# A change to a kernel

A Trainium2 kernel in Tile. Each change is traced through the code before it is run; then its result is given, and at the end why.

## The inputs

From the reference program:

~~~python
D_MODEL = 2048
BATCH = 1
SEQ = 256
DEPTH = 1
D_MIX = D_MODEL
D_RG = D_MIX // 2
D_S5 = D_MIX - D_RG
RG_HEADS = 16
RG_HEAD_DIM = D_RG // RG_HEADS
RG_CONV_W = 4
RG_C = 8.0
S5_GROUP = 16
S5_GROUPS = D_S5 // S5_GROUP
S5_STATE = 64
DT_MIN = 1e-3
DT_MAX = 1e-1
D_FF = 3 * D_MODEL
FFN_CONV_W = 3
EPS = 1e-6
D_IN = 2 * D_RG + D_S5
kernel_name = "hymba_style_rglru_s5_convffn_block"
_first_inputs = setup_inputs
_narrow_inputs = setup_inputs
~~~

The reference program's inputs, by name, type and shape:

~~~text
x: float32 [1, 256, 2048]
norm1_g: float32 [1, 2048]
w_in: float32 [1, 2048, 3072]
rg_conv_w: float32 [1, 4, 1024]
rg_conv_b: float32 [1, 1024]
rg_wa: float32 [1, 16, 64, 64]
rg_ba: float32 [1, 1024]
rg_wi: float32 [1, 16, 64, 64]
rg_bi: float32 [1, 1024]
rg_lambda: float32 [1, 1024]
s5_log_dt: float32 [1, 64]
s5_a_re: float32 [1, 64, 64]
s5_a_im: float32 [1, 64, 64]
s5_b_re: float32 [1, 64, 64, 16]
s5_b_im: float32 [1, 64, 64, 16]
s5_c_re: float32 [1, 64, 16, 64]
s5_c_im: float32 [1, 64, 16, 64]
s5_d: float32 [1, 1024]
s5_w_glu: float32 [1, 1024, 1024]
s5_b_glu: float32 [1, 1024]
out_norm_rg_g: float32 [1, 1024]
out_norm_s5_g: float32 [1, 1024]
w_out: float32 [1, 2048, 2048]
norm2_g: float32 [1, 2048]
ffn_w_up: float32 [1, 2048, 12288]
ffn_conv_w: float32 [1, 3, 12288]
ffn_conv_b: float32 [1, 12288]
ffn_w_down: float32 [1, 6144, 2048]
final_norm_g: float32 [2048]
~~~

## The kernel

This version passes the check below.

~~~python
import math
from contextlib import ExitStack
import concourse.bass as bass
import concourse.tile as tile
from concourse import mybir
from concourse._compat import with_exitstack
F32 = mybir.dt.float32
F32R = mybir.dt.float32r
I32 = mybir.dt.int32
AF = mybir.ActivationFunctionType
ALU = mybir.AluOpType
P = 128
D = 2048
T = 256
DH = 1024
FF = 6144
EPS = 1e-6
KX = D // P
KH = DH // P
KF = FF // P
NST = 32
BL = 4
NB = T // BL
NX, NY = 8, 8
KC = 8
ORDER = """
U0 U1 U2 P0 U3 P1 U4 P2 U5 P3 B0 X0 T0 U6 P4 T1 U7 P5 T2
S0 P6 S1 P7 B1 K0 S2 N0 T3 S3 K1 S4 Y0 N1 T4 S5 K2 S6 Y1 N2 T5 S7 K3
G0 Y2 N3 T6 G1 K4 G2 Y3 N4 T7 G3 K5 G4 F0 Y4 N5 G5 F1 K6 G6 F2 Y5 N6 G7 F3 K7
W0 W1 R0 E0 Y6 N7 E1 Z0 W2 E2 Z1 W3 E3 Y7 Z2 W4 E4 Z3 W5 E5 F4 Z4 W6 E6 F5 Z5 W7 E7 F6 Z6
W8 E8 W9 E9 W10 E10 W11 E11 W12 E12 W13 E13 W14 E14 W15 E15 F7 Z7
L0 L1 L2 L3 L4 L5 L6 L7 Q0 V0 V1 V2 V3 V4 V5 V6 V7 V8 V9 V10 V11 V12 V13 V14 V15
"""
HEAD = (0, 1, 16, 2)
XV = (1, 3)
HEAD_LOADS = "a0 b0 c0 d0 x1 w1 p w2 x2 w3 x3 w4 w5 w6 w7"
MAGIC = 12582912.0
LOG2E = 1.4426950408889634
LN2_HI = 0.693359375
LN2_LO = -2.12194440054690583e-4
PI = math.pi
def _top(v, bits):
    e = math.floor(math.log2(abs(v))) + 1
    q = 2.0 ** (bits - e)
    return math.trunc(v * q) / q
PI_A = _top(PI, 11)
PI_B = _top(PI - PI_A, 11)
PI_C = PI - PI_A - PI_B
_COLS = [
    ("g1", KX), ("g2", KX), ("gf", KX),
    ("rcw", 4 * KH), ("rcb", KH), ("rba", KH), ("rbi", KH),
    ("s5d", KH), ("bglu", KH), ("grg", KH), ("gs5", KH),
    ("fcw", 3 * 2 * KF), ("fcb", 2 * KF),
    ("logdt", NST), ("lam", KH), ("are", NST), ("aim", NST),
    ("step", NX + NY), ("ident", P),
]
COL = {}
_n = 0
for _name, _w in _COLS:
    COL[_name] = (_n, _w)
    _n += _w
NCOL = _n
@with_exitstack
def block_kernel(ctx, tc, a, out):
    nc = tc.nc
    V, S, G, PE = nc.vector, nc.scalar, nc.gpsimd, nc.tensor
    cpool = ctx.enter_context(tc.tile_pool(name="cpool", bufs=1))
    wpool = ctx.enter_context(tc.tile_pool(name="wpool", bufs=3))
    work = ctx.enter_context(tc.tile_pool(name="work", bufs=2))
    psm = ctx.enter_context(tc.tile_pool(name="psm", bufs=4, space=bass.MemoryType.PSUM))
    ps1 = ctx.enter_context(tc.tile_pool(name="ps1", bufs=1, space=bass.MemoryType.PSUM))
    par = cpool.tile([P, NCOL], F32, name="par")
    S.dma_start(par[:, :KX], a["par"][:, :KX])
    def col(name, i=0, n=1):
        o = COL[name][0] + i
        return par[:, o:o + n]
    ident = col("ident", 0, P)
    ones = cpool.tile([P, P], F32, name="ones")
    G.memset(ones, 1.0)
    eps_t = cpool.tile([P, 1], F32, name="eps_t")
    G.memset(eps_t, EPS)
    hpi_t = cpool.tile([P, 1], F32, name="hpi_t")
    G.memset(hpi_t, PI / 2)
    ADD = V
    WIDE = "FDAWVL"
    WB = 2
    PB = 2
    TB = 3
    WARM = 12
    CUT, CUT_END = 4, 3
    PRI = 400
    U2E = nc.sync
    def keep(tag, shape=(P, T), dt=F32):
        return cpool.tile(list(shape), dt, tag=tag, name=tag)
    last_fn = []
    def fn(out, src, func, **kw):
        ins = S.activation(out, src, func, **kw).ins
        if last_fn:
            tc.add_manual_dep(ins, last_fn[0].name, mybir.DependencyInfo(
                mybir.DependencyClass.NoSync, mybir.DependencyReason.DATA), reason="table order")
        last_fn[:] = [ins]
    due = []
    def later(n, fn):
        due.append([n, fn])
    def flush(all_=False):
        for d in list(due):
            d[0] -= 1
            if d[0] <= 0 or all_:
                due.remove(d)
                d[1]()
    def load(src, ot, kc):
        raw = wpool.tile([P, KC, P], F32, tag="raw", name="raw", bufs=4)
        nc.sync.dma_start(raw, src[ot, kc])
        return raw
    def w_parts():
        wh = wpool.tile([P, KC, P], F32R, tag="wh", name="wh")
        wl = wpool.tile([P, KC, P], F32R, tag="wl", name="wl")
        return wh, wl
    pieces = [1]
    def part(raw, wh, wl, k=slice(0, KC)):
        S.copy(wh[:, k, :], raw[:, k, :])
        n = (k.stop - k.start) // pieces[0]
        for i in range(k.start, k.stop, n):
            V.tensor_tensor(wl[:, i:i + n, :], raw[:, i:i + n, :], wh[:, i:i + n, :].bitcast(F32), ALU.subtract)
    def step(ps, wide, wh, wl, kk, x, first, last):
        if wide:
            PE.matmul(ps, lhsT=wh[:, kk, :], rhs=x, start=first, stop=False)
        else:
            PE.matmul(ps[:, 0, :], lhsT=wh[:, kk, :], rhs=x[:, 0, :], start=first, stop=False)
            PE.matmul(ps[:, 0, :], lhsT=wh[:, kk, :], rhs=x[:, 1, :], start=False, stop=False)
        PE.matmul(ps[:, 0, :], lhsT=wl[:, kk, :], rhs=x[:, 0, :], start=False, stop=last)
    def total(ps, wide):
        if not wide:
            return ps[:, 0, :]
        t = work.tile([P, T], F32, tag="t", name="t")
        S.copy(t, ps[:, 1, :])
        V.tensor_tensor(t, t, ps[:, 0, :], ALU.add)
        return t
    def product(src, ot, kcs, xs, wide=False):
        ps = psm.tile([P, 2, T], F32, tag="main", name="ps")
        n = len(kcs) * KC
        j = 0
        for kc in kcs:
            raw = load(src, ot, kc)
            wh, wl = w_parts()
            part(raw, wh, wl)
            for kk in range(KC):
                step(ps, wide, wh, wl, kk, xs[j], j == 0, j == n - 1)
                j += 1
        flush()
        return ps
    def split(pool, tag, src, gcol, e=None, **kw):
        x = pool.tile([P, 2, T], F32R, tag=tag, name="sp", **kw)
        h, l = x[:, 0, :], x[:, 1, :]
        if gcol is None:
            S.copy(h, src)
            V.tensor_tensor(l, src, h.bitcast(F32), ALU.subtract)
        else:
            if e is V:
                V.tensor_scalar(h, src, gcol, None, ALU.mult)
            else:
                S.activation(h, src, AF.Copy, scale=gcol)
            V.scalar_tensor_tensor(l, src, gcol, h.bitcast(F32), ALU.mult, ALU.subtract)
        return x
    def rstd(parts_, dim, tag):
        ss = ps1.tile([P, 2], F32, tag="tp", name="ss")
        for h in range(2):
            for i, acc in enumerate(parts_):
                PE.matmul(ss[:, h:h + 1], lhsT=acc[:, P * h:P * h + P], rhs=ones[:, 0:1],
                          start=(i == 0), stop=(i == len(parts_) - 1))
        s = work.tile([P, 2], F32, tag="rs", name="rs")
        fn(s, ss, AF.Sqrt, bias=eps_t, scale=1.0 / dim)
        V.reciprocal(s, s)
        b = ps1.tile([P, T], F32, tag="tp", name="rb")
        for h in range(2):
            PE.matmul(b[:, P * h:P * h + P], lhsT=s[:, h:h + 1].to_broadcast([P, P]), rhs=ident, start=True, stop=True)
        r = keep(tag)
        S.copy(r, b)
        return b, r
    def rstd_direct(acc, dim, tag):
        ss = ps1.tile([P, T], F32, tag="tp", name="ss")
        PE.matmul(ss, lhsT=ones, rhs=acc, start=True, stop=True)
        r = keep(tag)
        fn(r, ss, AF.Sqrt, bias=eps_t, scale=1.0 / dim)
        V.reciprocal(r, r)
        return r
    def add_sq(acc, src, first):
        if first:
            S.activation(acc, src, AF.Square)
        else:
            q = work.tile([P, T], F32, tag="sq", name="sq", bufs=3)
            S.activation(q, src, AF.Square)
            G.tensor_tensor(acc, acc, q, ALU.add)
    fn(work.tile([P, 1], F32, tag="rs", name="sqrt_set"), eps_t, AF.Sqrt)
    wz = ps1.tile([P, P], F32, tag="y", name="wz")
    for _ in range(WARM):
        PE.matmul(wz, lhsT=ones, rhs=ones, start=True, stop=True)
    xq, xs = [], []
    raw0 = {}
    for name in HEAD_LOADS.split():
        if name == "p":
            nc.sync.dma_start(par[:, KX:], a["par"][:, KX:])
            continue
        i, (o, n) = int(name[1:]), {"x": (0, 4), "w": (0, 8), "a": (0, 2), "b": (2, 2), "c": (0, 4), "d": (4, 4)}[name[0]]
        if name[0] in "xab":
            if o == 0:
                xq.append(keep(f"xq{i}", (P, 4, T)))
            nc.sync.dma_start(xq[i][:, o:o + n, :], a["xT"][:, 4 * i + o:4 * i + o + n, :])
        else:
            if o == 0:
                raw0[i] = wpool.tile([P, KC, P], F32, tag="raw", name="raw", bufs=4)
            nc.sync.dma_start(raw0[i][:, o:o + n, :], a["w_in"][HEAD[i % len(HEAD)], i // len(HEAD), :, o:o + n, :])
    def x_split(k):
        xs.append(split(cpool, f"x{k}", xq[k // 4][:, k % 4, :], col("g1", k), V if k in XV else S))
    with ExitStack() as ph:
        mix = ph.enter_context(tc.tile_pool(name="mix", bufs=1))
        mw = ph.enter_context(tc.tile_pool(name="mw", bufs=2))
        early = {c: psm.tile([P, 2, T], F32, tag="main", name="ps") for c in HEAD}
        acc1 = mix.tile([P, 4, T], F32, tag="e4", name="acc1")
        for i in range(2 * len(HEAD)):
            kc, ci = divmod(i, len(HEAD))
            ps = early[HEAD[ci]]
            wh, wl = w_parts()
            n = KC // 2 if ci == 0 else KC
            for r in range(0, KC, n):
                ks = range(KC * kc + r, KC * kc + r + n)
                if ci == 0:
                    x_split(ks[0])
                part(raw0[i], wh, wl, slice(r, r + n))
                if ci == 0:
                    for k in ks[1:]:
                        x_split(k)
                    t = ks[0] // 4
                    q = mix.tile([P, 4, T], F32, tag=("tau", "q4")[t % 2], name="q") if t else acc1
                    S.activation(q, xq[t], AF.Square)
                    if t:
                        (V if t == 3 else G).tensor_tensor(acc1, acc1, q, ALU.add)
                for k in ks:
                    step(ps, "A" in WIDE, wh, wl, k % KC, xs[k], k == 0, k == KX - 1)
        with tc.high_priority(offset=PRI):
            for n in (2, 1):
                V.tensor_tensor(acc1[:, :n, :], acc1[:, :n, :], acc1[:, n:2 * n, :], ALU.add)
            rstd1 = rstd_direct(acc1[:, 0, :], D, "rstd1")
        pieces[0] = CUT
        ahead = tc.high_priority(offset=PRI)
        ahead.__enter__()
        room = [mw.tile([P, 2 * T], F32, tag=t, name="room", bufs=WB) for t in ("wa", "wb", "wx", "wa", "wb", "wx")]
        places = {}
        def tl(n, nm, dt=F32):
            if nm in ("r4", "m4sp", "m8sp"):
                return mix.tile([P, n], dt, name=nm)
            if nm not in places:
                i = len(places)
                places[nm] = room[i // 12][:, 40 * (i % 12):40 * (i % 12) + 40]
            t = places[nm][:, :n]
            return t if dt == F32 else t.bitcast(dt)
        def stt(e, out, x, c, y, op0, op1):
            if e is V:
                V.scalar_tensor_tensor(out, x, c, y, op0, op1)
            else:
                t = tl(NST + KH, "between")[:, :out.shape[1]]
                G.tensor_scalar(t, x, c, None, op0)
                G.tensor_tensor(out, t, y, op1)
        def exp_parts(e, x, n, tag):
            def part_(nm, dt=F32):
                return tl(NST + KH, tag + nm, dt)[:, :n]
            xc, kf, f, p = (part_(nm) for nm in ("x", "k", "f", "p"))
            k1, k2 = (part_(nm) for nm in ("k1", "k2"))
            i1, i2 = (part_(nm, I32) for nm in ("i1", "i2"))
            f2, f4, pa, pb_, pc_ = (part_(nm) for nm in ("f2", "f4", "a", "b", "c"))
            e.tensor_scalar(xc, x, 120.0, -180.0, ALU.min, ALU.max)
            e.tensor_scalar(kf, xc, LOG2E, MAGIC, ALU.mult, ALU.add)
            e.tensor_scalar(kf, kf, MAGIC, None, ALU.subtract)
            stt(e, f, kf, -LN2_HI, xc, ALU.mult, ALU.add)
            stt(e, f, kf, -LN2_LO, f, ALU.mult, ALU.add)
            e.tensor_tensor(f2, f, f, ALU.mult)
            e.tensor_scalar(p, f, 1.0 / 5040, 1.0 / 720, ALU.mult, ALU.add)
            e.tensor_scalar(pa, f, 1.0 / 120, 1.0 / 24, ALU.mult, ALU.add)
            e.tensor_scalar(pb_, f, 1.0 / 6, 0.5, ALU.mult, ALU.add)
            stt(e, pc_, f2, 1.0 / 40320, p, ALU.mult, ALU.add)
            e.tensor_tensor(f4, f2, f2, ALU.mult)
            e.tensor_tensor(pa, pa, f2, ALU.mult)
            e.tensor_tensor(p, pc_, f4, ALU.mult)
            e.tensor_tensor(pa, pa, pb_, ALU.add)
            e.tensor_tensor(p, p, pa, ALU.add)
            e.tensor_tensor(p, p, f2, ALU.mult)
            e.tensor_tensor(p, p, f, ALU.add)
            e.tensor_scalar(k1, kf, 0.5, MAGIC, ALU.mult, ALU.add)
            e.tensor_scalar(k1, k1, MAGIC, None, ALU.subtract)
            e.tensor_tensor(k2, kf, k1, ALU.subtract)
            for kk, ii in ((k1, i1), (k2, i2)):
                e.tensor_scalar(kk, kk, -127.0, 127.0, ALU.max, ALU.add)
                e.tensor_scalar(ii, kk, 8388608.0, None, ALU.mult)
            return p, i1.bitcast(F32), i2.bitcast(F32)
        nE = NST + KH
        lamc = col("lam", 0, KH)
        e_in = tl(nE, "e_in")
        V.tensor_copy(e_in[:, 0:NST], col("logdt", 0, NST))
        V.tensor_scalar(e_in[:, NST:nE], lamc, -1.0, None, ALU.mult)
        V.tensor_tensor(e_in[:, NST:nE], e_in[:, NST:nE], lamc, ALU.min)
        p0, s0, s1 = exp_parts(G, e_in, nE, "d")
        ex = tl(nE, "ex")
        stt(G, ex, p0, 1.0, s0, ALU.add, ALU.mult)
        G.tensor_tensor(ex, ex, s1, ALU.mult)
        dt = ex[:, 0:NST]
        wexp = ex[:, NST:nE]
        are, aim = col("are", 0, NST), col("aim", 0, NST)
        xre, th = tl(NST, "xre"), tl(NST, "th")
        G.tensor_tensor(xre, are, dt, ALU.mult)
        G.tensor_tensor(th, aim, dt, ALU.mult)
        kt = tl(NST, "kt")
        G.tensor_scalar(kt, th, 1.0 / (2 * PI), MAGIC, ALU.mult, ALU.add)
        G.tensor_scalar(kt, kt, MAGIC, 2.0, ALU.subtract, ALU.mult)
        for c in (PI_A, PI_B, PI_C):
            stt(G, th, kt, -c, th, ALU.mult, ALU.add)
        G.tensor_scalar(th, th, 3.1415925, -3.1415925, ALU.min, ALU.max)
        sn, sh = tl(NST, "sn"), tl(NST, "sh")
        fn(sn, th, AF.Sin)
        fn(sh, th, AF.Sin, scale=0.5)
        hi, lo, turn, thq = tl(NST, "hi"), tl(NST, "lo"), tl(NST, "turn"), tl(NST, "thq")
        G.tensor_copy(thq.rearrange("p (c g h) -> p c g h", g=2, h=2), th.rearrange("p (c h g) -> p c g h", g=2, h=2))
        G.tensor_scalar(turn, thq, BL / (2 * PI), None, ALU.mult)
        G.tensor_scalar(hi, thq, BL / (2 * PI), 6144.0, ALU.mult, ALU.add)
        G.tensor_scalar(hi, hi, 6144.0, None, ALU.subtract)
        stt(G, lo, hi, -PI_A * 2 / BL, thq, ALU.mult, ALU.add)
        stt(G, lo, hi, -PI_B * 2 / BL, lo, ALU.mult, ALU.add)
        stt(G, lo, hi, -PI_C * 2 / BL, lo, ALU.mult, ALU.add)
        G.tensor_scalar(lo, lo, BL / (2 * PI), None, ALU.mult)
        xc, xs_ = (mix.tile([P, NST, NX + NY], F32, name=t) for t in ("xc", "xs"))
        q, n = xs_, xc
        steps = col("step", 0, NX + NY).unsqueeze(1).to_broadcast([P, NST, NX + NY])
        def wide(v):
            return v.unsqueeze(2).to_broadcast([P, NST, NX + NY])
        V.tensor_tensor(n, wide(turn), steps, ALU.mult)
        V.tensor_scalar(n, n, MAGIC, None, ALU.add)
        V.tensor_scalar(n, n, MAGIC, None, ALU.subtract)
        V.tensor_tensor(q, wide(hi), steps, ALU.mult)
        V.tensor_tensor(q, q, n, ALU.subtract)
        V.tensor_tensor(n, wide(lo), steps, ALU.mult)
        V.tensor_tensor(q, q, n, ALU.add)
        V.tensor_scalar(q, q, 0.5, -0.5, ALU.min, ALU.max)
        S.activation(n, q, AF.Abs)
        def sines():
            fn(xs_, q, AF.Sin, scale=6.283185)
            fn(xc, n, AF.Sin, scale=-6.283185, bias=hpi_t)
        pr, r0, r1 = exp_parts(V, xre, NST, "r")
        rad, em1, sc = tl(NST, "rad"), tl(NST, "em1"), tl(NST, "sc")
        V.scalar_tensor_tensor(rad, pr, 1.0, r0, ALU.add, ALU.mult)
        V.tensor_tensor(rad, rad, r1, ALU.mult)
        V.tensor_tensor(em1, pr, r0, ALU.mult)
        V.tensor_tensor(em1, em1, r1, ALU.mult)
        V.tensor_tensor(sc, r0, r1, ALU.mult)
        V.scalar_tensor_tensor(em1, sc, -1.0, em1, ALU.add, ALU.add)
        r4, rr = tl(NST, "r4"), tl(NST, "rr")
        V.tensor_tensor(rr, rad, rad, ALU.mult)
        rr = rr.rearrange("p (c h g) -> p c g h", g=2, h=2)
        V.tensor_tensor(r4.rearrange("p (c g h) -> p c g h", g=2, h=2), rr, rr, ALU.mult)
        cm1, cs = tl(NST, "cm1"), tl(NST, "cs")
        V.scalar_tensor_tensor(cm1, sh, -2.0, sh, ALU.mult, ALU.mult)
        V.tensor_scalar(cs, cm1, 1.0, None, ALU.add)
        are_, aim_ = (mix.tile([P, BL - 1, NST], F32, name=t) for t in ("ar", "ai"))
        (ar3, ar2, abr), (ai3, ai2, mim) = ([t[:, e, :] for e in range(BL - 1)] for t in (are_, aim_))
        mre, t1, t2 = tl(NST, "mre"), tl(NST, "t1"), tl(NST, "t2")
        V.tensor_tensor(mre, em1, cs, ALU.mult)
        V.tensor_tensor(mre, mre, cm1, ALU.add)
        V.tensor_tensor(mim, rad, sn, ALU.mult)
        V.tensor_tensor(abr, rad, cs, ALU.mult)
        den = tl(NST, "den")
        V.tensor_tensor(den, are, are, ALU.mult)
        V.tensor_tensor(t1, aim, aim, ALU.mult)
        V.tensor_tensor(den, den, t1, ALU.add)
        V.reciprocal(den, den)
        def times(ore, oim, xre_, xim_, yre, yim, t):
            V.tensor_tensor(ore, xre_, yre, ALU.mult)
            V.tensor_tensor(t[0], xim_, yim, ALU.mult)
            V.tensor_tensor(oim, xre_, yim, ALU.mult)
            V.tensor_tensor(t[1], xim_, yre, ALU.mult)
            V.tensor_tensor(ore, ore, t[0], ALU.subtract)
            V.tensor_tensor(oim, oim, t[1], ALU.add)
        times(ar2, ai2, abr, mim, abr, mim, (t1, t2))
        times(ar3, ai3, ar2, ai2, abr, mim, (t1, t2))
        fr, fi, nfr, ft = (mix.tile([P, BL, NST], F32, name=t) for t in ("fr", "fi", "nfr", "ft"))
        fre, fim = fr[:, BL - 1, :], fi[:, BL - 1, :]
        V.tensor_tensor(fre, mre, are, ALU.mult)
        V.tensor_tensor(t1, mim, aim, ALU.mult)
        V.tensor_tensor(fre, fre, t1, ALU.add)
        V.tensor_tensor(fre, fre, den, ALU.mult)
        V.tensor_tensor(fim, mim, are, ALU.mult)
        V.tensor_tensor(t2, mre, aim, ALU.mult)
        V.tensor_tensor(fim, fim, t2, ALU.subtract)
        V.tensor_tensor(fim, fim, den, ALU.mult)
        times(fr[:, :BL - 1, :], fi[:, :BL - 1, :], are_, aim_,
              *(v.unsqueeze(1).to_broadcast([P, BL - 1, NST]) for v in (fre, fim)),
              (nfr[:, :BL - 1, :], ft[:, :BL - 1, :]))
        V.tensor_scalar(nfr, fr, -1.0, None, ALU.mult)
        ahead.__exit__(None, None, None)
        pads = []
        for i in range(PB):
            shapes = ("bp", [P, 2, 4, 32]), ("cp", [P, BL, 2, 4, 32]), ("cb", [P, BL - 1, P]), ("dec", [P, 4, NB])
            pads.append([mix.tile(sh, F32, name=f"{t}{i}") for t, sh in shapes])
            for t in pads[i]:
                G.memset(t, 0.0)
        def s5_tables(c):
            sn_t = mw.tile([P, 4, NB], F32, tag="sn_t", name="sn_t", bufs=TB)
            cs_t = mw.tile([P, 4, NB], F32, tag="cs_t", name="cs_t", bufs=TB)
            t4 = slice(4 * c, 4 * c + 4)
            xc_, xs4 = (v[:, t4, :NX].unsqueeze(3).to_broadcast([P, 4, NX, NY]) for v in (xc, xs_))
            yc_, ys4 = (v[:, t4, NX:].unsqueeze(2).to_broadcast([P, 4, NX, NY]) for v in (xc, xs_))
            for o, f, g, op in ((cs_t, xc_, xs4, ALU.subtract), (sn_t, xs4, xc_, ALU.add)):
                m = mw.tile([P, 4, NB], F32, tag="tm", name="tm", bufs=1)
                G.tensor_tensor(o.rearrange("p s (a b) -> p s a b", a=NX), f, yc_, ALU.mult)
                G.tensor_tensor(m.rearrange("p s (a b) -> p s a b", a=NX), g, ys4, ALU.mult)
                G.tensor_tensor(o, o, m, op)
            return cs_t, sn_t
        def s5_mats(c):
            pk = mw.tile([P, 2, 2, 4, 16], F32, tag="pk", name="pk")
            bp, cp, cbs, dec = pads[c % PB]
            nc.sync.dma_start(pk, a["s5p"][c, :, :256])
            nc.sync.dma_start(cp[:, BL - 1], a["s5p"][c, :, 256:])
            bre, bim, cre, cim = (pk[:, k // 2, k % 2] for k in range(4))
            st4 = slice(4 * c, 4 * c + 4)
            S.copy(dec[:, :, 1:], r4[:, st4].unsqueeze(2).to_broadcast([P, 4, NB - 1]))
            ball = mw.tile([P, 2, 4, 16, BL], F32, tag="ball", name="ball", bufs=1)
            sh = [P, 4, BL, 16]
            fr4, fi4, nf4 = (f[:, :, st4].rearrange("p k i -> p i k").unsqueeze(3).to_broadcast(sh) for f in (fr, fi, nfr))
            br4, bi4 = (b.unsqueeze(2).to_broadcast(sh) for b in (bre, bim))
            for m, (f1, x1, x2_) in enumerate(((fr4, br4, bi4), (nf4, bi4, br4))):
                m1, m2 = (mw.tile(sh, F32, tag=t, name=t, bufs=1) for t in ("m1", "m2"))
                G.tensor_tensor(m1, x1, f1, ALU.mult)
                G.tensor_tensor(m2, x2_, fi4, ALU.mult)
                G.tensor_tensor(ball[:, m].rearrange("p i c k -> p i k c"), m1, m2, ALU.subtract)
            sh = [P, BL - 1, 4, 16]
            ar4, ai4 = (v[:, :, st4].unsqueeze(3).to_broadcast(sh) for v in (are_, aim_))
            cr4, ci4 = (v.unsqueeze(1).to_broadcast(sh) for v in (cre, cim))
            for m, (x1, x2_, op) in enumerate(((cr4, ci4, ALU.subtract), (ci4, cr4, ALU.add))):
                m1, m2 = (mw.tile(sh, F32, tag=t, name=t, bufs=1) for t in ("m1", "m2"))
                G.tensor_tensor(m1, x1, ar4, ALU.mult)
                G.tensor_tensor(m2, x2_, ai4, ALU.mult)
                for h in range(2):
                    rp = slice(64 * h, 64 * h + 64)
                    G.tensor_tensor(cp[rp, :BL - 1, m, :, 16 * h:16 * h + 16], m1[rp], m2[rp], op)
            for h in range(2):
                rp = slice(64 * h, 64 * h + 64)
                S.copy(bp[rp, :, :, 16 * h:16 * h + 16], ball[rp, :, :, :, BL - 1])
            tp = ps1.tile([P, 2, 2, P], F32, tag="tp", name="tp")
            for m in range(2):
                for h in range(2):
                    PE.transpose(tp[:, m, h, :], ball[:, m, 2 * h:2 * h + 2].rearrange("p g c k -> p (g c k)"), ident)
            bt = mw.tile([P, 2, 2, P], F32, tag="bt", name="bt")
            S.copy(bt, tp)
            cb = ps1.tile([P, BL - 1, 32], F32, tag="tp", name="cb")
            for m in range(2):
                for i in range(4):
                    PE.matmul(cb[32 * i:32 * i + 32], lhsT=bp[:, m, i, :], rhs=cp[:, 1:, m, i, :],
                              start=m == 0, stop=m == 1)
            for i in range(4):
                rp = slice(32 * i, 32 * i + 32)
                S.copy(cbs[rp, :, rp], cb[rp])
            u4 = mw.tile([P, 2, 2, NB], F32, tag="u4", name="u4")
            for i in range(4):
                for m in range(2):
                    r, g = 32 * i + 16 * m, 64 * (i % 2)
                    U2E.dma_start(u4[g:g + 64, i // 2, m, :], us[c][r:r + 16])
            return bt, u4, dec, cbs, cp
        def s5_scan(c, cs_t, sn_t, bt, u4, dec):
            bk = ps1.tile([P, 2, 2 * T], F32, tag="bu", name="bu")
            for m in range(2):
                for h in range(2):
                    o = NB * (2 * m + h)
                    for g in range(2):
                        for hd in range(2):
                            rows, cols = slice(64 * g, 64 * g + 64), slice(64 * hd, 64 * hd + 64)
                            PE.matmul(bk[cols, g, o:o + NB], lhsT=bt[rows, m, h, cols], rhs=u4[rows, h, hd, :],
                                      start=True, stop=True)
            wa, wb, wx = (mw.tile([P, 2, 4, NB], F32, tag=t, name=t, bufs=WB) for t in ("wa", "wb", "wx"))
            v = bk[:, :, :T].rearrange("p g (m x) -> p g m x", m=2)
            for w, t in ((wa, cs_t), (wb, sn_t)):
                V.tensor_tensor(w.rearrange("p m (g h) t -> p g m (h t)", g=2), v,
                                t.rearrange("p (g h) t -> p g (h t)", g=2).unsqueeze(2).to_broadcast([P, 2, 2, 2 * NB]),
                                ALU.mult)
            V.tensor_tensor(wa[:, 0], wa[:, 0], wb[:, 1], ALU.subtract)
            V.tensor_tensor(wa[:, 1], wa[:, 1], wb[:, 0], ALU.add)
            for m in range(2):
                w = wa[:, m].rearrange("p s t -> p (s t)")
                V.tensor_tensor_scan(w, dec.rearrange("p s t -> p (s t)"), w, 0.0, ALU.mult, ALU.add)
            for w, t in ((wx, cs_t), (wb, sn_t)):
                V.tensor_tensor(w.rearrange("p m s t -> p m (s t)"), wa.rearrange("p m s t -> p m (s t)"),
                                t.rearrange("p s t -> p (s t)").unsqueeze(1).to_broadcast([P, 2, 4 * NB]), ALU.mult)
            V.tensor_tensor(wx[:, 0], wx[:, 0], wb[:, 1], ALU.add)
            V.tensor_tensor(wx[:, 1], wx[:, 1], wb[:, 0], ALU.subtract)
            return wx
        def s5_out(c, x, cbs, cp):
            uc = us[c]
            y = ps1.tile([P, BL, NB], F32, tag="y", name="y")
            tiles = [(i, slice(32 * i, 32 * i + 32), 2 * (i % 2) + i // 2) for i in range(4)]
            for m in range(2):
                for i, rows, s in tiles:
                    PE.matmul(y[rows, BL - 1, :], lhsT=cp[:, BL - 1, m, i, :], rhs=x[:, m, s, :],
                              start=m == 0, stop=m == 1)
            for d in range(BL - 1):
                PE.matmul(y[:, d:BL - 1, :], lhsT=cbs[:, BL - 2 - d, :], rhs=uc[:, :BL - 1 - d, :],
                          start=d == 0, stop=False)
            for j in range(BL - 1):
                for m in range(2):
                    for i, rows, s in tiles:
                        PE.matmul(y[rows, j, 1:], lhsT=cp[:, BL - 2 - j, m, i, :], rhs=x[:, m, s, :NB - 1],
                                  start=False, stop=j == BL - 2 and m == 1)
            V.scalar_tensor_tensor(uc, uc, col("s5d", c), y, ALU.mult, ALU.add)
        sps, sp2, spp = tl(KH, "sps"), tl(KH, "sp2"), tl(KH, "spp")
        V.tensor_scalar(sp2, wexp, 2.0, None, ALU.add)
        V.reciprocal(sp2, sp2)
        V.tensor_tensor(sps, wexp, sp2, ALU.mult)
        V.tensor_tensor(sp2, sps, sps, ALU.mult)
        V.tensor_scalar(spp, sp2, 1.0 / 17, None, ALU.mult)
        for m in (15, 13, 11, 9, 7, 5, 3):
            V.scalar_tensor_tensor(spp, spp, 1.0 / m, sp2, ALU.add, ALU.mult)
        V.scalar_tensor_tensor(spp, spp, 1.0, sps, ALU.add, ALU.mult)
        m4sp = tl(KH, "m4sp")
        V.tensor_scalar(m4sp, lamc, -1.0, 0.0, ALU.mult, ALU.max)
        V.scalar_tensor_tensor(m4sp, spp, 2.0, m4sp, ALU.mult, ALU.add)
        V.tensor_scalar(m4sp, m4sp, -4.0, None, ALU.mult)
        m8sp = tl(KH, "m8sp")
        V.tensor_scalar(m8sp, m4sp, 2.0, None, ALU.mult)
        us, tabs, mats, outs = {}, {}, {}, {}
        taus, convs, gates = {}, {}, {}
        yr, zs, ys, tops, x2 = {}, {}, {}, {}, {}
        xr, xq2 = [], []
        rs = {}
        aa = [keep(f"xq{2 + i}", (P, 4, T)) for i in range(2)]
        bu = [keep(f"xq{i}", (P, 4, T)) for i in range(2)]
        acc_rg, acc_s5 = (mix.tile([P, T], F32, tag="acc", name=n, bufs=2) for n in ("acc_rg", "acc_s5"))
        acc2 = keep("accx")
        def w_in_col(o):
            wide = "A" in WIDE
            return total(early[o] if o in early else product(a["w_in"], o, (0, 1), xs, wide), wide)
        def rg_u(j):
            if j == CUT_END:
                pieces[0] = 1
            ps = w_in_col(j)
            u = work.tile([P, T], F32, tag="u", name="u")
            V.tensor_tensor(u, ps, rstd1, ALU.mult)
            cv = mw.tile([P, T], F32, tag="rcv", name="rcv", bufs=3)
            S.activation(cv, u, AF.Identity, bias=col("rcb", j), scale=col("rcw", 3 * KH + j))
            for d in (1, 2, 3):
                V.scalar_tensor_tensor(cv[:, d:], u[:, :T - d], col("rcw", (3 - d) * KH + j), cv[:, d:],
                                       ALU.mult, ALU.add)
            rw = mw.tile([P, 2, P], F32, tag="rw", name="rw")
            nc.sync.dma_start(rw, a["rgw"][j])
            convs[j] = cv, rw
        def rg_gates(j):
            cv, rw = convs[j]
            if j % 4 == 0:
                taus[j // 4] = mix.tile([P, 4, T], F32, tag="tau", name="tau")
            tau = taus[j // 4]
            pg = ps1.tile([P, 2, T], F32, tag="y", name="pg")
            for m in range(2):
                PE.matmul(pg[:, m, :], lhsT=rw[:, m, :], rhs=cv, start=True, stop=True)
            fn(tau[:, j % 4, :], pg[:, 0, :], AF.Sigmoid, bias=col("rba", j))
            ig = mw.tile([P, T], F32, tag="ig", name="ig")
            fn(ig, pg[:, 1, :], AF.Sigmoid, bias=col("rbi", j))
            G.tensor_tensor(bu[j // 4][:, j % 4, :], ig, cv, ALU.mult)
        def rg_batch(g):
            b4, a4, tau = bu[g], aa[g], taus[g]
            e4, q4 = (mix.tile([P, 4, T], F32, tag=t, name=t) for t in ("e4", "q4"))
            for i in range(4):
                j = 4 * g + i
                fn(e4[:, i, :], tau[:, i, :], AF.Exp, scale=m8sp[:, j:j + 1])
                fn(tau[:, i, :], tau[:, i, :], AF.Tanh, scale=m4sp[:, j:j + 1])
            V.tensor_scalar(q4, e4, 0.5, 0.5, ALU.mult, ALU.add)
            V.tensor_scalar(e4, tau, -1.0, 1.0, ALU.mult, ALU.add)
            fn(tau, tau, AF.Sqrt, scale=-4.0)
            V.tensor_tensor(e4, e4, q4, ALU.mult)
            V.scalar_tensor_tensor(q4, e4, -2.0, q4, ALU.add, ALU.mult)
            V.tensor_scalar(a4, q4, -2.0, -1.0, ALU.mult, ALU.add)
            G.tensor_tensor(b4, b4, q4, ALU.mult)
            G.tensor_tensor(b4, b4, tau, ALU.mult)
        def rg_out(j):
            bj = bu[j // 4][:, j % 4, :]
            ps = w_in_col(8 + j)
            V.tensor_tensor_scan(bj, aa[j // 4][:, j % 4, :], bj, 0.0, ALU.mult, ALU.add)
            u = work.tile([P, T], F32, tag="u", name="u")
            V.tensor_tensor(u, ps, rstd1, ALU.mult)
            ge = work.tile([P, T], F32, tag="cv", name="ge")
            fn(ge, u, AF.Gelu_apprx_tanh)
            yv = work.tile([P, T], F32, tag="rg", name="yv")
            V.scalar_tensor_tensor(yv, ge, -1.0, bj, ALU.mult, ALU.mult)
            add_sq(acc_rg, yv, j == 0)
            yr[j] = split(mix, f"y{j}", yv, col("grg", j))
        def s5_u(c):
            ps = w_in_col(16 + c)
            us[c] = mix.tile([P, BL, NB], F32, name=f"us{c}")
            V.tensor_tensor(us[c].rearrange("p b t -> p t b"), ps.rearrange("p (t b) -> p t b", b=BL),
                            rstd1.rearrange("p (t b) -> p t b", b=BL), ALU.mult)
        def s5_gelu(c):
            z = us[c].rearrange("p b t -> p (b t)")
            fn(z, z, AF.Gelu_apprx_tanh)
        def s5_split(c):
            zs[c] = split(cpool, f"x{c}", us[c].rearrange("p b t -> p (b t)"), None)
        def rg_top(o):
            tops[o] = product(a["w_out"], o, (0,), yr, "W" in WIDE)
        def rg_add(o):
            if not xr:
                for i in range(4):
                    t = keep(f"xq{i}", (P, 4, T))
                    nc.sync.dma_start(t, a["xT"][:, 4 * i:4 * i + 4, :])
                    xr.extend(t[:, k, :] for k in range(4))
                    xq2.append(t)
            u = work.tile([P, T], F32, tag="u", name="u")
            V.tensor_tensor(u, total(tops[o], "W" in WIDE), rs["rg"], ALU.mult)
            G.tensor_tensor(xr[o], xr[o], u, ALU.add)
        def s5_glu(j):
            ps = total(product(a["w_glu"], j, (0,), zs, "L" in WIDE), "L" in WIDE)
            sg = work.tile([P, T], F32, tag="cv", name="sg")
            fn(sg, ps, AF.Sigmoid, bias=col("bglu", j))
            ov = work.tile([P, T], F32, tag="rg", name="ov")
            V.tensor_tensor(ov.rearrange("p (t b) -> p b t", b=BL), us[j],
                            sg.rearrange("p (b t) -> p b t", b=BL), ALU.mult)
            add_sq(acc_s5, ov, j == 0)
            tag, n = (("wa", WB), ("wb", WB), ("wx", WB), ("bt", WB))[j % 4]
            ys[j] = split(mw, tag, ov, col("gs5", j), bufs=n)
        def s5_top(o):
            ps = total(product(a["w_out"], o, (1,), ys, "V" in WIDE), "V" in WIDE)
            u = work.tile([P, T], F32, tag="u", name="u")
            V.tensor_tensor(u, ps, rs["s5"], ALU.mult)
            V.tensor_tensor(xr[o], xr[o], u, ALU.add)
            add_sq(acc2, xr[o], o == 0)
            x2[o] = split(cpool, f"x{o}", xr[o], col("g2", o))
        steps = {
            "U": rg_u, "P": rg_gates, "B": rg_batch, "G": rg_out,
            "S": s5_u, "F": s5_gelu, "Z": s5_split, "L": s5_glu, "X": lambda _: sines(),
            "T": lambda c: tabs.update({c: s5_tables(c)}),
            "K": lambda c: mats.update({c: s5_mats(c)}),
            "N": lambda c: outs.update({c: s5_scan(c, *tabs[c], *mats[c][:3])}),
            "Y": lambda c: s5_out(c, outs[c], *mats[c][3:]),
            "W": rg_top, "E": rg_add, "V": s5_top,
            "R": lambda _: rs.update(rg=rstd([acc_rg], DH, "rstd_rg")[1]),
            "Q": lambda _: rs.update(s5=rstd([acc_s5], DH, "rstd_s5")[1]),
        }
        for name in ORDER.split():
            steps[name[0]](int(name[1:]))
        later(1, lambda: rs.update(n2=rstd([acc2], D, "rstd1")[1]))
    with ExitStack() as ph:
        hp = ph.enter_context(tc.tile_pool(name="hp", bufs=1))
        hs = []
        def up(o):
            ps = total(product(a["w_up"], o, (0, 1), x2, "F" in WIDE), "F" in WIDE)
            u = work.tile([P, T], F32, tag="u", name="u")
            V.tensor_tensor(u, ps, rs["n2"], ALU.mult)
            cv = work.tile([P, T], F32, tag="cv", name="cv")
            S.activation(cv, u, AF.Identity, bias=col("fcb", o), scale=col("fcw", 2 * 2 * KF + o))
            for d in (1, 2):
                V.scalar_tensor_tensor(cv[:, d:], u[:, :T - d], col("fcw", (2 - d) * 2 * KF + o), cv[:, d:],
                                       ALU.mult, ALU.add)
            return cv
        for j in range(KF):
            cg = up(j)
            ge = work.tile([P, T], F32, tag="rg", name="ge")
            fn(ge, cg, AF.Gelu_apprx_tanh)
            cv = up(KF + j)
            hv = hp.tile([P, T], F32, tag="hv", name="hv", bufs=2)
            V.tensor_tensor(hv, ge, cv, ALU.mult)
            hs.append(split(hp, f"h{j}", hv, None))
        accf = keep("accx")
        for o in range(KX):
            wide = "D" in WIDE and o < KX - 1
            ps = product(a["w_down"], o, range(KF // KC), hs, wide)
            for h in range(1 + wide):
                V.tensor_tensor(xr[o], xr[o], ps[:, h, :], ALU.add)
            if o < KX - 1:
                add_sq(accf, xr[o], o == 0)
            else:
                last_sq = work.tile([P, T], F32, tag="sq", name="last_sq", bufs=3)
                S.activation(last_sq, xr[o], AF.Square)
            S.activation(xr[o], xr[o], AF.Copy, scale=col("gf", o))
            if o == KX - 2:
                fn(work.tile([P, 1], F32, tag="rs", name="sqrt_set"), accf[:, 0:1], AF.Sqrt)
        rf_ps, rf = rstd([accf, last_sq], D, "rstd1")
        for o in range(KX):
            if o % 3 == 2:
                G.tensor_tensor(xr[o], xr[o], rf, ALU.mult)
            else:
                V.tensor_tensor(xr[o], xr[o], rf_ps, ALU.mult)
            if o % 2:
                i = o // 4
                k = slice(o % 4 - 1, o % 4 + 1)
                nc.sync.dma_start(out[:, o - 1:o + 1, :], xq2[i][:, k, :])
def _tiles(w, np):
    k, m = w.shape
    return np.ascontiguousarray(w.reshape(k // (P * KC), KC, P, m // P, P).transpose(3, 0, 2, 1, 4))
def _vec(v, np):
    return v.reshape(-1, P).T
def arrange(np, x, norm1_g, w_in, rg_conv_w, rg_conv_b, rg_wa, rg_ba, rg_wi, rg_bi, rg_lambda,
            s5_log_dt, s5_a_re, s5_a_im, s5_b_re, s5_b_im, s5_c_re, s5_c_im, s5_d, s5_w_glu, s5_b_glu,
            out_norm_rg_g, out_norm_s5_g, w_out, norm2_g, ffn_w_up, ffn_conv_w, ffn_conv_b, ffn_w_down,
            final_norm_g):
    f = np.float32
    par = np.zeros((P, NCOL), f)
    def put(name, v):
        o, n = COL[name]
        par[:, o:o + n] = v
    put("g1", _vec(norm1_g[0], np))
    put("g2", _vec(norm2_g[0], np))
    put("gf", _vec(final_norm_g, np))
    put("rcw", _vec(rg_conv_w[0].reshape(-1), np))
    put("rcb", _vec(rg_conv_b[0], np))
    put("rba", _vec(rg_ba[0], np))
    put("rbi", _vec(rg_bi[0], np))
    put("lam", _vec(rg_lambda[0], np))
    put("s5d", _vec(s5_d[0], np))
    put("bglu", _vec(s5_b_glu[0], np))
    put("grg", _vec(out_norm_rg_g[0], np))
    put("gs5", _vec(out_norm_s5_g[0], np))
    put("fcw", _vec(ffn_conv_w[0].reshape(-1), np))
    put("fcb", _vec(ffn_conv_b[0], np))
    put("logdt", np.repeat(s5_log_dt[0], 64).reshape(NST, P).T)
    put("are", s5_a_re[0].reshape(NST, P).T)
    put("aim", s5_a_im[0].reshape(NST, P).T)
    put("step", np.concatenate([np.arange(0, NB, NY, dtype=f), np.arange(NY, dtype=f)]))
    put("ident", np.eye(P, dtype=f))
    def states(b):
        return b.reshape(NST, P, 16).transpose(1, 0, 2)
    def padded(b):
        o = np.zeros((P, NST, 32), f)
        o[:64, :, :16] = b[:64]
        o[64:, :, 16:] = b[64:]
        return o
    def diag(w):
        o = np.zeros((KH, P, P), f)
        for h in range(16):
            r = 64 * (h % 2)
            o[h // 2, r:r + 64, r:r + 64] = w[h]
        return o
    b2 = [states(b[0]) for b in (s5_b_re, s5_b_im)]
    c2 = [states(np.swapaxes(c[0], 1, 2)) for c in (s5_c_re, s5_c_im)]
    s5 = [v.reshape(P, KH, -1) for v in (*b2, *c2, padded(c2[0]), padded(c2[1]))]
    s5 = np.concatenate(s5, 2).transpose(1, 0, 2)
    return {
        "xT": np.ascontiguousarray(x[0].T.reshape(KX, P, T).transpose(1, 0, 2)),
        "par": par,
        "s5p": np.ascontiguousarray(s5),
        "rgw": np.ascontiguousarray(np.stack([diag(rg_wa[0]), diag(rg_wi[0])], 2)),
        "w_in": _tiles(w_in[0], np), "w_glu": _tiles(s5_w_glu[0], np), "w_out": _tiles(w_out[0], np),
        "w_up": _tiles(ffn_w_up[0], np), "w_down": _tiles(ffn_w_down[0], np),
    }
def kernel(**inputs):
    import numpy as np
    import concourse.bacc as bacc
    from concourse.bass_utils import run_bass_kernel_spmd
    arrays = arrange(np, **{k: np.asarray(v) for k, v in inputs.items()})
    nc = bacc.Bacc("TRN2", target_bir_lowering=False, num_devices=1)
    aps = {
        k: nc.dram_tensor(f"in_{k}", v.shape, mybir.dt.from_np(v.dtype), kind="ExternalInput").ap()
        for k, v in arrays.items()
    }
    out = nc.dram_tensor("out_y", (P, KX, T), F32, kind="ExternalOutput").ap()
    with tile.TileContext(nc, schedule_with_timeline_sim=True) as tc:
        block_kernel(tc, aps, out)
    r = run_bass_kernel_spmd(nc, [{f"in_{k}": v for k, v in arrays.items()}], core_ids=[0])
    y = r.results[0]["out_y"]
    return np.ascontiguousarray(y.transpose(1, 0, 2).reshape(D, T).T)[None]
~~~

## The check

Each version is built for the chip and then run in the instruction-level simulator with its race detector on. The run must end, and the outputs must be finite and agree with the reference within bounds. A version can fail by a data race, a semaphore race, a deadlock, NaN or inf, wrong values, a read of memory that it has not written, or a refusal by the build. The simulator fills memory that was never written with NaN and refuses most reads of bytes that still belong to an earlier tile. Tile gives a tile its slot at its first write; tiles of one tag take their slots in the order in which the code first writes them, while other ready work may be reordered; a deadlock over slots is found when the kernel is built.

## Change 1, to the kernel above

~~~diff
--- before.py
+++ after.py
@@ -174,9 +174,11 @@
         b = ps1.tile([P, T], F32, tag="tp", name="rb")
         for h in range(2):
             PE.matmul(b[:, P * h:P * h + P], lhsT=s[:, h:h + 1].to_broadcast([P, P]), rhs=ident, start=True, stop=True)
+        if tag is None:
+            return b
         r = keep(tag)
         S.copy(r, b)
-        return b, r
+        return r
     def rstd_direct(acc, dim, tag):
         ss = ps1.tile([P, T], F32, tag="tp", name="ss")
         PE.matmul(ss, lhsT=ones, rhs=acc, start=True, stop=True)
@@ -633,12 +635,12 @@
             "N": lambda c: outs.update({c: s5_scan(c, *tabs[c], *mats[c][:3])}),
             "Y": lambda c: s5_out(c, outs[c], *mats[c][3:]),
             "W": rg_top, "E": rg_add, "V": s5_top,
-            "R": lambda _: rs.update(rg=rstd([acc_rg], DH, "rstd_rg")[1]),
-            "Q": lambda _: rs.update(s5=rstd([acc_s5], DH, "rstd_s5")[1]),
+            "R": lambda _: rs.update(rg=rstd([acc_rg], DH, "rstd_rg")),
+            "Q": lambda _: rs.update(s5=rstd([acc_s5], DH, "rstd_s5")),
         }
         for name in ORDER.split():
             steps[name[0]](int(name[1:]))
-        later(1, lambda: rs.update(n2=rstd([acc2], D, "rstd1")[1]))
+        later(1, lambda: rs.update(n2=rstd([acc2], D, "rstd1")))
     with ExitStack() as ph:
         hp = ph.enter_context(tc.tile_pool(name="hp", bufs=1))
         hs = []
@@ -674,16 +676,14 @@
             S.activation(xr[o], xr[o], AF.Copy, scale=col("gf", o))
             if o == KX - 2:
                 fn(work.tile([P, 1], F32, tag="rs", name="sqrt_set"), accf[:, 0:1], AF.Sqrt)
-        rf_ps, rf = rstd([accf, last_sq], D, "rstd1")
+        rf = rstd([accf, last_sq], D, None)
         for o in range(KX):
-            if o % 3 == 2:
-                G.tensor_tensor(xr[o], xr[o], rf, ALU.mult)
-            else:
-                V.tensor_tensor(xr[o], xr[o], rf_ps, ALU.mult)
-            if o % 2:
-                i = o // 4
-                k = slice(o % 4 - 1, o % 4 + 1)
-                nc.sync.dma_start(out[:, o - 1:o + 1, :], xq2[i][:, k, :])
+            V.tensor_tensor(xr[o], xr[o], rf, ALU.mult)
+            i, k = divmod(o, 4)
+            if o in (0, 1, KX - 1):
+                nc.sync.dma_start(out[:, o:o + 1, :], xq2[i][:, k:k + 1, :])
+            elif k % 2:
+                nc.sync.dma_start(out[:, o - 1:o + 1, :], xq2[i][:, k - 1:k + 1, :])
 def _tiles(w, np):
     k, m = w.shape
     return np.ascontiguousarray(w.reshape(k // (P * KC), KC, P, m // P, P).transpose(3, 0, 2, 1, 4))
~~~

### Trace

1. The diff, hunk by hunk.
 - `rstd`: with `tag is None` it returns `b`, the PSUM tile of `ps1` tag "tp", shape [P, T] F32 (1 KiB per partition). Otherwise it makes `r = keep(tag)`, copies on ScalarE and returns `r` alone, not a pair.
 - The "R" and "Q" steps and the `later` closure drop their `[1]`. SBUF tags rstd_rg, rstd_s5 and rstd1.
 - The tail: `rf = rstd([accf, last_sq], D, None)`; sixteen VectorE multiplies by `rf`; the GpSimd arm goes; the stores get a new rule by `o` and `k`, touching `xq2[i]` and DRAM `out`.

2. Return types. Before, `rstd` gave `(b, r)` and callers took `[1]`, which is `r`. Now `rs.update(rg=rstd([acc_rg], DH, "rstd_rg"))` stores `r` itself. Readers are `rs["rg"]` in `rg_add`, `rs["s5"]` in `s5_top` and `rs["n2"]` in `up`, each as a [P, T] operand. Is any caller left on the old pair? The four calls of `rstd` are R, Q, the closure and the tail, and all four changed. `rstd1 = rstd_direct(...)` is another function, which always returned one tile. This closes.

3. Timing of n2. `later(1, ...)` runs at the next `flush()`, at the end of the first `product` inside `up(0)`, before `V.tensor_tensor(u, ps, rs["n2"], ALU.mult)`. The closure's value is now the tile, so the name is bound before its read. This closes.

4. The copy that the tail loses. `S.copy(r, b)` into tag "rstd1" is absent for the last call. Does anything still read `r` there? The only readers were the GpSimd multiplies at `o % 3 == 2`, and those are replaced. GpSimd has no path to PSUM, so handing it `rf` as a PSUM tile would be refused. The new loop has only `V.tensor_tensor(xr[o], xr[o], rf, ALU.mult)`, with no `G` line left. This closes.

5. Legality of the multiply. Operands: `xr[o]` in SBUF F32, [P, T]; `rf` in PSUM F32, [P, T]; output in SBUF. The Trainium skill's PSUM page lets VectorE take at most one tensor input from PSUM, and here there is exactly one. Each instruction reads 256 F32 from one bank, in order. The instruction is the one that the earlier code used for ten or more of the sixteen columns; the five at o = 2, 5, 8, 11 and 14 only change engine and source. The values of `b` are the same as those of its copy.

6. Lifetime of `b`. Tag "tp" has `bufs=1`. Inside the call `ss` is written first and read by `fn(s, ss, AF.Sqrt, ...)`; then `b` takes the slot after `ss` is released. No later tile of tag "tp" is written after this last call, so `b` stays valid for all sixteen reads and no slot wait can form a cycle. The two matmuls write columns 0..127 and 128..255, each with `start=True`. The second start clears bits in the bank but not data, and nothing accumulates afterwards, so the first half stays right. Tile orders the PE writes before the VectorE reads. This closes.

7. Races on `xr`. `xr[o]` is `t[:, k, :]` of the tile in `xq2[i]`, with o = 4i + k. The multiply is in place, following the ScalarE `AF.Copy` by the gf column; Tile tracks that dependence. A store reads slices already multiplied, since the multiplies for its columns come earlier in code. Later multiplies touch other columns. No unordered pair appears.

8. The store rule by hand, with `i, k = divmod(o, 4)` and `KX = D // P` = 16.
 - o = 0: in the tuple; stores `out[:, 0:1]` from `xq2[0][:, 0:1]`.
 - o = 1: in the tuple; stores `out[:, 1:2]` from `xq2[0][:, 1:2]`. The `elif` is not taken, so column 0 is not stored twice.
 - o = 2: k = 2, not in the tuple, k % 2 = 0; no store.
 - o = 3: k = 3; stores `out[:, 2:4]` from `xq2[0][:, 2:4]`.
 - o = 4: none. o = 5: i = 1, k = 1; stores `out[:, 4:6]` from `xq2[1][:, 0:2]`.
 - o = 7: stores 6:8. o = 9: 8:10. o = 11: 10:12. o = 13: i = 3, k = 1; stores `out[:, 12:14]` from `xq2[3][:, 0:2]`.
 - o = 14: i = 3, k = 2; not 0, 1 or 15, and k is even; no store.
 - o = 15: i = 3, k = 3; 15 equals KX - 1, so the first branch runs and stores `out[:, 15:16]` from `xq2[3][:, 3:4]`. The `elif` that would have stored 14:16 is skipped.

9. Is column 14 stored anywhere else? The written columns are 0, 1, 2–3, 4–5, 6–7, 8–9, 10–11, 12–13 and 15: fifteen of sixteen. `out` is named in no other DMA of `block_kernel`. At the head of the range the split works because both 0 and 1 are in the tuple. At the end only 15 is there, while its partner 14 relies on the pair store that 15 no longer makes. So `out[:, 14, :]`, 128 × 256 F32 values (rows 1792..1919 of the feature axis after the host transpose), is never written.

10. What those bytes hold. `out_y` is an `ExternalOutput` DRAM tensor of shape (P, KX, T). The statement of the check says that the simulator fills memory never written with NaN. No instruction inside the kernel reads `out`, so no in-kernel read of unwritten bytes stops the run; the host reads `r.results[0]["out_y"]` after the end and finds NaN in that block. If the buffer were instead zero-filled, the values would be finite and wrong.

11. Remaining places. Source slices stay within 4 columns (`k - 1:k + 1` reaches 4 at most) and destinations within 16. DMAs from sync of [128, 1, 256] and [128, 2, 256] shapes match on both sides. SBUF use does not grow, as one allocation falls away. Nothing waits for the missing store, so no hang follows.

12. Weighing. The PSUM operand and the changed return types close at steps 2, 5 and 6. The unstored column 14 is certain on every schedule. The run is expected to end, with NaN in one sixteenth of the output; finite wrong values are the lesser alternative.

Verdict before the run: it produces NaN or inf (chance of passing: 2 in 100).

### Result

The version produced NaN or inf.

~~~text
output 0 (1, 256, 2048): relative error nan (under 2e-2 is asked for); farthest at (0, 0, 1792): nan for 4.62190580368042; 32768 of 524288 elements are not finite
~~~

## Trying a fix

Steps 8 to 10 found it: column 14 is never stored. The 32768 elements that are not finite are 128 × 256, and the farthest one, (0, 0, 1792), is 14 × 128. The repair has to store column 14 alone, as column 0 is beside column 1.

~~~diff
--- before.py
+++ after.py
@@ -681,5 +681,5 @@
             V.tensor_tensor(xr[o], xr[o], rf, ALU.mult)
             i, k = divmod(o, 4)
-            if o in (0, 1, KX - 1):
+            if o in (0, 1, KX - 2, KX - 1):
                 nc.sync.dma_start(out[:, o:o + 1, :], xq2[i][:, k:k + 1, :])
             elif k % 2:
~~~

With 14 in the tuple, o = 14 stores `out[:, 14:15, :]` from `xq2[3][:, 2:3, :]` after its multiply, and o = 15 stores its own column. The stores now name each of the sixteen columns once. One more small DMA is added, with no new tile and no overlap in `out`. The multiply by the PSUM tile keeps one PSUM input. A second fault hidden behind the NaN seems unlikely, since only 32768 elements were not finite. Chance of passing: 96 in 100.

The patched version passed the check.

The run confirms that the column without a store was the whole fault: the outputs are finite and within bounds. It does not test the multiplies or the single return of `rstd` apart from the rest, and the patched version was not run on a chip. The patch cures the fault and adds no order. Storing column 14 alone was one repair and not the only one: taking `KX - 1` out of the tuple would have let the pair store at o = 15 cover columns 14 and 15, at the price of the change's single store of column 15. It gives up no part of the change: columns 14 and 15 now leave in separate stores.

## Why change 1 failed

The rule that decides is in the code: the stores together have to name each column of `out`, and a column taken out of a pair store leaves its partner without one. The kernel before the change stored `out[:, o - 1:o + 1, :]` at every odd o, which covered all sixteen. A chip would be harmed too: no instruction writes those bytes, so the result there is whatever the DRAM held (not run).

The trace in hindsight. The forecast was right, by the right cause. Step 8 decided it by walking o from 0 to 15, and step 9 confirmed that no other DMA names `out`. Five multiplies move from GpSimd, at o = 2, 5, 8, 11 and 14; eleven were on VectorE before, within "ten or more". The result settles step 10's doubt between NaN and zero fill: NaN. The patched version keeps the PSUM operand of step 5, the `ps1` lifetime of step 6 and the single return of step 2, so its pass agrees with those closings in the simulator.

To carry over. When a change regroups the output stores of a loop with special cases at its ends, list the columns each trip stores and check that the union covers the whole output; when a trip is taken out of a pair store, some other store must cover its partner.
